# A change to a kernel

A Trainium2 kernel in Tile. Each change is traced through the code before it is run; then its result is given, and at the end why.

## The inputs

From the reference program:

~~~python
D_MODEL = 1024
BATCH = 1
SEQ = 1024
DEPTH = 1
HGRN_EXPAND = 128
HGRN_WIDTH = D_MODEL
HGRN_HEADS = HGRN_WIDTH // HGRN_EXPAND
HGRN_HEAD_V = HGRN_WIDTH // HGRN_HEADS
HGRN_CHUNK = 16
POOL_WINDOWS = (2, 4, 8, 16)
POOL_GROUPS = len(POOL_WINDOWS)
POOL_WIDTH = D_MODEL
POOL_GROUP_DIM = POOL_WIDTH // POOL_GROUPS
D_FF = 4 * D_MODEL
IN_COLS = 4 * HGRN_WIDTH + POOL_WIDTH + 2 * D_MODEL
DEEPNORM_ALPHA = (2.0 * DEPTH) ** 0.25
DEEPNORM_BETA = (8.0 * DEPTH) ** -0.25
LN_EPS = 1e-5
RMS_EPS = 1e-6
kernel_name = "hgrn2_multiscale_pool_gated_hybrid_deepnorm"
_drawn_inputs = setup_inputs
def setup_inputs(seed: int = 0) -> dict:
    key = jax.random.key(seed)
    ks = jax.random.split(key, 15)
    f32 = jnp.float32
    nrm = lambda k, s: jax.random.normal(k, s, f32)
    return {
        "x": nrm(ks[0], (BATCH, SEQ, D_MODEL)),
        "w_in": nrm(ks[1], (DEPTH, D_MODEL, IN_COLS)) * D_MODEL ** -0.5,
        "lb_logits": nrm(ks[2], (DEPTH + 1, HGRN_WIDTH)) * 0.5,
        "hgrn_norm_g": 1.0 + 0.05 * nrm(ks[3], (DEPTH, HGRN_WIDTH)),
        "w_a": nrm(ks[4], (DEPTH, HGRN_WIDTH, D_MODEL)) * HGRN_WIDTH ** -0.5,
        "w_pool": nrm(ks[5], (DEPTH, POOL_GROUPS, POOL_GROUP_DIM, POOL_GROUP_DIM)) * POOL_GROUP_DIM ** -0.5,
        "pool_scale": 1.0 + 0.05 * nrm(ks[6], (DEPTH, POOL_WIDTH)),
        "w_out": nrm(ks[7], (DEPTH, D_MODEL, D_MODEL)) * (D_MODEL ** -0.5) * DEEPNORM_BETA,
        "ln1_g": 1.0 + 0.05 * nrm(ks[8], (DEPTH, D_MODEL)),
        "ln1_b": 0.02 * nrm(ks[9], (DEPTH, D_MODEL)),
        "w_up": nrm(ks[10], (DEPTH, D_MODEL, D_FF)) * D_MODEL ** -0.5,
        "w_down": nrm(ks[11], (DEPTH, D_FF, D_MODEL)) * (D_FF ** -0.5) * DEEPNORM_BETA,
        "ln2_g": 1.0 + 0.05 * nrm(ks[12], (DEPTH, D_MODEL)),
        "ln2_b": 0.02 * nrm(ks[13], (DEPTH, D_MODEL)),
    }
def setup_inputs(seed=0):
    import zlib
    import numpy as np
    out = dict(_drawn_inputs(seed))
    spreads = {}
    factors = {'lb_logits': 6.24, 'hgrn_norm_g': 8.0, 'pool_scale': 4.593, 'ln1_b': 2.727, 'ln2_b': 2.755}
    for name, (base, spread) in spreads.items():
        noise = np.random.default_rng([zlib.crc32(name.encode()), seed]).standard_normal(out[name].shape)
        drawn = base * np.exp(spread * noise) if base else spread * noise
        out[name] = __import__('jax').numpy.asarray(drawn.astype(out[name].dtype))
    for name, factor in factors.items():
        out[name] = (out[name] * factor).astype(out[name].dtype)
    return out
~~~

## The kernel

This version passes the check below. Parts that the changes do not touch are left out, as marked.

~~~python
import math
from contextlib import ExitStack, contextmanager, nullcontext
import concourse.bass as bass
import concourse.tile as tile
from concourse import mybir
from concourse.masks import make_identity
from concourse._compat import with_exitstack
F32 = mybir.dt.float32
F32R = mybir.dt.float32r
U32 = mybir.dt.uint32
AF = mybir.ActivationFunctionType
ALU = mybir.AluOpType
# ... lines 13 to 20 left out
CH = HALF // P
# ... lines 22 to 66 left out
):
    nc = tc.nc
    V, A, G, PE = nc.vector, nc.scalar, nc.gpsimd, nc.tensor
# ... lines 70 to 76 left out
    stat = ctx.enter_context(tc.tile_pool(name="stat", bufs=1))
# ... lines 78 to 87 left out
    hg_tags = ["hg", "sc"]
    def ps_tile(tag="pj", bufs=4):
        if tag == "hg":
            hg_tags.append(hg_tags.pop(0))
            tag, bufs = hg_tags[-1], 1
        return pp.tile([P, HALF], F32, tag=tag, name=nm("ps_" + tag), bufs=bufs)
    def f(t):
        return t.bitcast(F32)
    def mm3(ps, terms):
        n = len(terms)
        for i, (wh, wl, xh, xl) in enumerate(terms):
            PE.matmul(ps, wh, xh, start=i == 0, stop=False)
            PE.matmul(ps, wh, xl, start=False, stop=False)
            PE.matmul(ps, wl, xh, start=False, stop=i == n - 1)
    def split_act(src):
        t = act_tile()
        hi, lo = t[:, 0], t[:, 1]
        A.copy(hi, src)
        V.tensor_sub(lo, src, f(hi))
        return hi, lo
    def split(src, tile_of):
        hi, lo = tile_of(), tile_of()
        A.copy(hi, src)
        V.tensor_sub(lo, src, f(hi))
        return hi, lo
    def split_into(t, src):
        hi = A.copy(t[:, 0], src)
        return V.tensor_sub(t[:, 1], src, f(t[:, 0])), hi
    ident = const.tile([P, P], F32, name="ident")
    make_identity(nc, ident)
    cmask = const.tile([P, 2, P], F32, name="cmask")
    G.memset(cmask, 1.0)
    G.affine_select(
        out=cmask[:, 0], in_=cmask[:, 0], compare_op=ALU.is_ge, fill=0.0, base=0,
        pattern=[[1, P]], channel_multiplier=-1,
    )
    for b in range(4):
        part = cmask[b * 32 : (b + 1) * 32, 1]
        G.affine_select(
            out=part, in_=part, compare_op=ALU.is_ge, fill=0.0, base=-32 * (3 - b),
            pattern=[[1, P]], channel_multiplier=-1,
        )
    eps_rms = const.tile([P, 1], F32, name="eps_rms")
    G.memset(eps_rms, RMS_EPS)
    eps_ln = const.tile([P, 1], F32, name="eps_ln")
    G.memset(eps_ln, LN_EPS)
    inv_n = const.tile([P, HALO], F32, name="inv_n")
    for i in range(HALO):
        G.memset(inv_n[:, i : i + 1], 1.0 / (i + 1))
    r = [None] * 8
    xp = {name: [None] * CH for name in ("a11", "a12", "a22", "s1", "s2", "s3", "s4")}
    made_last, made_hi, made_kp = {}, {}, {}
    @contextmanager
    def behind_parts(name):
        with tc.issue_after(made_last[name]), tc.issue_after(made_hi[name]):
            yield
    def transposed(tiles, off, kp, tag):
        ps = ps_tile(tag, 4 if tag == "pj" else 2)
        for c in range(CH):
            done = PE.transpose(ps[:, c * P : (c + 1) * P], tiles[c][:, off + kp * P : off + (kp + 1) * P], ident)
        return ps, done.ins
    def in_parts(name, kp, src):
        xp[name][kp] = act_tile()
        made_last[name], made_hi[name] = made_kp[name, kp] = [i.ins for i in split_into(xp[name][kp], src)]
    xt = [[None] * CH for _ in range(3)]
    def minus_sum(out, a, b):
        V.scalar_tensor_tensor(out, a, -1.0, b, ALU.mult, ALU.subtract)
    def first_tokens(name, *tags):
        for kp in range(CH):
            ps, _ = transposed(r[:CH], HALF if name == "a12" else 0, kp, tags[kp % len(tags)])
            in_parts(name, kp, ps)
# ... lines 159 to 165 stand in the diff
            t, x = act_tile(), xt[right][kp]
# ... lines 167 to 173 stand in the diff
        for kp in range(CH):
            if name in ("s3", "a22"):
                ps, done = transposed(r[CH:], HALF if name == "a22" else 0, kp, tags[kp % len(tags)])
                turned.append(done)
                if normal:
                    t = s[kp] if name == "s3" else half_act()
                    normed(t, ps, kp + CH * (name == "a22"))
                    ps = t
            if name == "s3":
                V.tensor_sub(s[kp], a11[kp], ps)
            elif name == "s1":
                V.tensor_add(a11[kp], s[kp], a11[kp])
            elif name == "s4":
                V.tensor_sub(a12[kp], a12[kp], s[kp])
            in_parts(name, kp, dict(s3=s, s2=s, s1=a11, s4=a12)[name][kp] if name != "a22" else ps)
            if name == "a22":
                V.tensor_sub(s[kp], ps, s[kp])
        return turned
    def prod(ps, w, name, first):
        wh, wl = w
        for k in range(CH):
            th, tl = xp[name][k][:, 0], xp[name][k][:, 1]
            with tc.high_priority(PRIO_WHOLE) if k else nullcontext():
# ... lines 197 to 203 stand in the diff
        rows_of = src[kh * HALF : (kh + 1) * HALF, :].rearrange("(k p) c -> p k c", p=P)
        done = nc.sync.dma_start(out=t, in_=rows_of[:, :, c : c + t.shape[2]])
        return t, done
    def wide_blocks(src, c1, tile_of):
        raw = [wide_block(src, kh, c1, tile_of().rearrange("p k n c -> p k (n c)"))[0] for kh in range(2)]
        return [raw[kh][:, :, n * P : (n + 1) * P] for kh in range(2) for n in range(2)]
    def loaded_blocks(src, c1, c2, done=None):
        raw = {}
        for i in ((0, 0), (1, 0), "t", (0, 1), (1, 1)):
            raw[i] = block_tile(), None
            if i != "t":
                raw[i] = wide_block(src, i[0], (c1, c2)[i[1]], raw[i][0])
        if done is not None:
            done.append(raw[1, 1][1])
        return [raw[i][0] for i in ((0, 0), (0, 1), (1, 0), (1, 1), "t")]
    def w_tile():
        return wq.tile([P, CH, P], F32R, tag="w", name=nm("w"), bufs=NW)
    hi_of, lo_of, last_act, last_add = [], [], [None], [None]
    def w_part(src):
        hi, lo = w_tile(), w_tile()
        hi_of.append(A.copy(hi, src).ins)
        lo_of.append(V.tensor_sub(lo, src, f(hi)).ins)
        return hi, lo
    @contextmanager
    def behind_weight(n=-1):
        with tc.issue_after(hi_of[n]), tc.issue_after(lo_of[n]):
            yield
    def noted(i):
        last_act[0] = i.ins
        return i
    def behind_act():
        return tc.issue_after(last_act[0])
    def behind_add():
        return tc.issue_after(last_add[0])
    n_c = [0]
    def c_wide(short=None):
        n_c[0] += short is None
        pool, n = (wq, 2) if (n_c[0] % 3 == 0 if short is None else short) else (ca, 4)
        return pool.tile([P, HALF + 2 * HALO], F32, tag="c", name=nm("c"), bufs=n)[:, : HALO + HALF]
    spare = []
    def c_tile(short=None):
        return spare.pop() if spare else c_wide(short)[:, HALO:]
    def c_soon():
        return c_tile(True)
    def c_late():
        return c_tile(False)
    def pair(raw, rooms, takes, pz_tag="pj", twin=False, pc_tag="pj", turned=False):
        b11, b12, b21, b22, t = raw if len(raw) == 5 else (*raw, None)
        c, ps = {}, {}
        def copied(room, ps):
            t = room()
            noted(A.copy(t, ps))
            return t
        def added(t, ps):
            last_add[0] = V.tensor_add(t, t, ps).ins
            return t
        def make_t3():
            c["t"] = block_tile() if t is None else t
            V.tensor_sub(c["t"], b22, b12)
        def t3():
            if twin:
                make_t3()
            return w_part(c["t"])
        def t2():
            if not twin:
                make_t3()
                make_t2()
            return w_part(b12)
        def make_t2():
            if turned:
# ... lines 274 to 276 left out
        def t4():
            if twin:
                make_t2()
            if turned:
# ... lines 281 to 284 left out
        def t1():
            if turned:
# ... lines 287 to 290 left out
        def p1(w):
            ps["a"] = ps_tile()
            prod(ps["a"], w, "a11", True)
            c[11] = copied(rooms[0], ps["a"])
        def p2(w):
            if pz_tag == "pj":
                ps["z"] = ps_tile()
            ps["c"] = ps_tile(pc_tag, 4 if pc_tag == "pj" else 2)
            prod(ps["c"], w, "a12", True)
        def p7(w):
            if pz_tag != "pj":
                ps["z"] = ps_tile(pz_tag, 2)
            prod(ps["z"], w, "s3", True)
            with tc.high_priority(PRIO):
                takes[0](added(c[11], ps["c"]))
                c[22] = copied(rooms[2], ps["z"])
        def p6(w):
            prod(ps["a"], w, "s2", False)
            with tc.high_priority(PRIO):
                c[21] = copied(rooms[1], ps["a"])
                if twin:
                    takes[2](added(c[21], ps["z"]))
        def p4(w):
            prod(ps["z"], w, "a22", False)
            if not twin:
                with tc.high_priority(PRIO):
                    takes[2](added(c[21], ps["z"]))
        def p5(w):
            prod(ps["a"], w, "s1", False)
            with tc.high_priority(PRIO):
                takes[3](added(c[22], ps["a"]))
        def p3(w):
            prod(ps["a"], w, "s4", False)
            with tc.high_priority(PRIO):
                takes[1](ps["a"])
        def t0():
            return w_part(b11)
        def b_21():
            return w_part(b21)
        def b_22():
            return w_part(b22)
        middle = (
            ((t3, p7), (t4, p4), (t2, p6), (t1, p5)) if twin else ((t2, p6), (t3, p7), (t1, p5), (t4, p4))
        )
        return tuple(
            ((operand,), ((operand, product),)) for operand, product in ((t0, p1), (b_21, p2), *middle, (b_22, p3))
        )
    turning = [iter(())]
    def run(*pairs, made=(), behind=()):
        for i, steps in enumerate(zip(*pairs)):
            made_now = list(made[i]) if made else []
            if made_now:
                made_now.pop(0)()
            with tc.issue_after(made_last[behind[i]]) if behind and behind[i] else nullcontext():
                ws = [{operand: operand() for operand in operands} for operands, _ in steps]
            for n in range(len(ws[0])):
                if made_now:
                    made_now.pop(0)()
                for w, (_, products) in zip(ws, steps):
                    operand, product = products[n]
                    product(w[operand])
                    next(turning[0], None)
    pending = []
    def finish_pending():
        while pending:
            pending.pop(0)()
    def run_ahead(steps):
        for (operand,), ((_, product),) in steps:
            w = operand()
            finish_pending()
            def product_and_turn(product=product, w=w):
                product(w)
# ... lines 363 to 376 stand in the diff
        with behind_parts("s3"):
            run(third[:1])
        run(*(p[3 : 5] for p in pairs), made=made[1:], behind=behind[1:])
        run(third[1:2])
        run(*(p[5 :] for p in pairs), made=made[3:], behind=behind[3:])
    def row_tile():
        return w_tile().rearrange("p k c -> p (k c)")
    def dram(name, width=HALF):
        return hd.tile([P, width], F32, tag=name, name=name)
    vd = [[dram(f"v{u}_{nh}", CH * HALF) for nh in range(2)] for u in range(2)]
    ca = ctx.enter_context(tc.tile_pool(name="ca", bufs=4, reuse_waits="tile"))
    wq = w_scope.enter_context(tc.tile_pool(name="wq", bufs=1, side="right", reuse_waits="tile"))
    with tc.tile_pool(name="xr", bufs=8, side="right", reuse_waits="tile") as xr:
        prm_r = xr.tile([48, P], F32, tag="prm", name="prm_r", bufs=1)
        nc.scalar.dma_start(out=prm_r[0:16, :], in_=lb_logits.rearrange("l (j p) -> (l j) p", p=P))
        nc.scalar.dma_start(out=prm_r[16:24, :], in_=hgrn_norm_g[0].rearrange("(j p) -> j p", p=P))
        nc.scalar.dma_start(out=prm_r[24:32, :], in_=pool_scale[0].rearrange("(j p) -> j p", p=P))
        nc.scalar.dma_start(out=prm_r[32:40, :], in_=ln1_g[0].rearrange("(j p) -> j p", p=P))
        nc.scalar.dma_start(out=prm_r[40:48, :], in_=ln1_b[0].rearrange("(j p) -> j p", p=P))
        prm = const.tile([P, 64], F32, name="prm")
        ps = ps_tile("hg", 2)
        def idle_products(n):
            for _ in range(n):
                done = PE.matmul(ps[:, P : 2 * P], ident, ident, start=True, stop=True)
            return done.ins
        g_col, pscale = prm[:, 16:24], prm[:, 24:32]
        gain_of, bias_of = ([prm[:, n + k : n + k + 1] for k in range(KT)] for n in (32, 40))
        lb = const.tile([P, 8], F32, name="lb")
        one_lb = const.tile([P, 8], F32, name="one_lb")
        e01 = const.tile([P, 16], F32, name="e01")
        x_rows = [xr.tile([P, CH, D], F32, name=f"x{u}", bufs=1) for u in range(2)]
        for t in range(8):
            r[t] = x_rows[t // CH][:, t % CH]
        xt[:] = (
            [xr.tile([P, HALF], F32, name=f"xt{i}", bufs=1) for i in range(CH)],
            [r[c][:, :HALF] for c in range(CH)], [r[c][:, HALF:] for c in range(CH)],
        )
        def load_x(u, w):
            rows_of = x2[u * HALF : (u + 1) * HALF, w].rearrange("(t p) c -> p t c", p=P)
            return nc.sync.dma_start(out=x_rows[u][:, :, w], in_=rows_of)
        def act_rows():
            return [f(act_tile()) for _ in range(2)]
        def wide_rows():
            return [xr.tile([P, CH, HALF], F32, tag="b", name=nm("b"), bufs=1)]
        def raw_tile_rows():
            return [block_tile((1, HALF)) for _ in range(4)]
        def load_block(tiles, kh, nh, ks=None):
            n = CH // len(tiles)
            for i, t in enumerate(tiles):
                k0, k1 = ks or (i * n, i * n + n)
                rows_of = w_in[kh * HALF + k0 * P : kh * HALF + k1 * P, 2 * D + nh * HALF : 2 * D + (nh + 1) * HALF]
                nc.sync.dma_start(out=t[:, k0:k1] if ks else t, in_=rows_of.rearrange("(k p) c -> p k c", p=P))
        def rows_of_block(tiles):
            return [t[:, k] for t in tiles for k in range(CH // len(tiles))]
        blocks = b11, b22, b21, b12 = wide_rows(), raw_tile_rows(), act_rows(), act_rows()
        for k0, k1 in ((0, 1), (1, 2), (2, 4)):
            load_x(0, slice(k0 * P, k1 * P))
            load_block(b11, 0, 0, (k0, k1))
        load_x(0, slice(HALF, D))
        load_block(b21, 1, 0)
        load_x(1, slice(0, HALF))
        load_block(b22, 1, 1)
        load_block(b12, 0, 1)
        last_x = load_x(1, slice(HALF, D))
        b11, b22, b21, b12 = (rows_of_block(t) for t in blocks)
        def parts(rows):
            return [split(row, row_tile) for row in rows]
        def three(ps, w, name, k, c, first):
            t = slice(c * P, (c + 1) * P)
            th, tl = xp[name][k][:, 0, t], xp[name][k][:, 1, t]
            PE.matmul(ps, th, w[k][0], start=first, stop=False, skip_group_check=True)
            PE.matmul(ps, th, w[k][1], start=False, stop=False, skip_group_check=True)
            PE.matmul(ps, tl, w[k][0], start=False, stop=k == CH - 1, skip_group_check=True)
# ... lines 450 to 457 left out
        def by_rows(w, name, take):
            for c in range(CH):
                ps = ps_tile("hg", 2)
# ... lines 461 to 481 left out
        def take_p4(c, ps):
            c21[c] = r[CH + c][:, HALF:]
            taken["a22", c] = V.tensor_add(c21[c], c22[c], ps).ins
        def take_p6(c, ps):
            made_last["p6"] = taken["s2", c] = V.tensor_add(c21[c], c21[c], ps).ins
# ... lines 487 to 495 left out
        def first_turned(kp, tag):
            banks[kp], done = transposed(r[:CH], 0, kp, tag)
            in_parts("a11", kp, banks[kp])
            return done
        def row_parts(kp, behind):
            lo_done, hi_done = made_kp["a11", behind]
            with tc.issue_after(lo_done), tc.issue_after(hi_done):
                w.extend(parts([b11[kp]]))
        def first_products(k, cs):
            th, tl = xp["a11"][k][:, 0], xp["a11"][k][:, 1]
            for t, wk in ((th, w[k][0]), (th, w[k][1]), (tl, w[k][0])):
                for c in cs:
                    done = PE.matmul(
                        chain[c], t[:, c * P : (c + 1) * P], wk, start=k == 0 and t is th and wk is w[k][0],
                        stop=k == CH - 1 and t is tl, skip_group_check=True,
                    )
            return done.ins
# ... lines 513 to 516 left out
        turned = first_turned(0, "tr")
        with tc.issue_after(turned):
            done = idle_products(IDLE_PRODUCTS[1])
        with tc.issue_after(done):
            done = first_products(0, (0, 1))
        with tc.issue_after(done):
            first_turned(1, "tr")
            row_parts(1, 0)
            first_products(0, (2, 3))
            done = PE.transpose(ps[:, 0:48], prm_r, ident[0:48, 0:48]).ins
        V.tensor_copy(prm[:, 0:48], ps[:, 0:48])
        with tc.issue_after(done):
            done = first_products(1, (0, 1))
        with tc.issue_after(done):
            first_turned(2, "hg")
            row_parts(2, 2)
            first_turned(3, "hg")
# ... lines 534 to 538 left out
        with behind_parts("a11"):
# ... lines 540 to 546 left out
            V.tensor_scalar(one_lb, lb, -1.0, 1.0, ALU.mult, ALU.add)
# ... lines 548 to 550 left out
        with tc.issue_after(done):
            first_tokens("a12", "tr")
# ... lines 553 to 556 left out
        with behind_parts("a11"):
            w = parts(b21)
        second_tokens("s3", "tr")
# ... lines 560 to 564 left out
        second_tokens("a22", "tr")
        c22_rooms = iter(r[CH:])
        by_rows(w, "s3", copied(c22, lambda: next(c22_rooms)[:, :HALF]))
        with behind_parts("s3"):
# ... lines 569 to 572 left out
        second_tokens("s2")
# ... lines 574 to 576 left out
        with tc.issue_after(taken["a22", 1]):
            second_tokens("s1")
        onto_chain(w, "s2", False, take_p6)
        with tc.issue_after(taken["a22", 1]):
# ... lines 581 to 587 left out
        with tc.issue_after(taken["s2", 1]):
            second_tokens("s4")
        onto_chain(w, "s1", False, take_p5)
        with behind_parts("s1"):
            w = parts(b22)
        onto_chain(w, "s4", False, take_p3)
# ... lines 594 to 599 left out
    osd = {name: [dram(f"{name}_{kp}") for kp in range(CH)] for name in ("s1", "s2", "s3", "s4")}
# ... lines 601 to 605 left out
        raw = [block_tile((HALF,)) for _ in range(2)]
# ... lines 607 to 614 left out
    def o_operand(name, queue=None):
        where = dict(a11=lambda kp: od[kp][0], a12=lambda kp: od[kp + CH][0], a22=lambda kp: od[kp + CH][1])
        for kp in range(CH):
# ... lines 618 to 621 left out
            if queue is None:
                last_load[0] = load.ins
            split_into(xp[name][kp], t)
    FIRST = {(0, 0): ("s3", "s2", "s4"), (0, 1): ("s1",), (1, 0): (), (1, 1): ()}
    ONTO = {(0, 0): (), (0, 1): ("s3", "s2", "s4"), (1, 0): ("s4",), (1, 1): ("s2", "s1", "s4")}
# ... lines 627 to 637 left out
    with tc.tile_pool(name="tmp", bufs=1, side="right", reuse_waits="tile") as tmp:
# ... lines 639 to 651 left out
        def small(tag, shape, bufs=2):
# ... lines 653 to 655 left out
        def head_inputs(h, behind=()):
# ... lines 657 to 666 left out
            def take_q(u):
                def take(src):
                    t = qs[u] = tt("q")
                    noted(A.activation(t, src, AF.Sigmoid))
                    V.scalar_tensor_tensor(t, src, QSCALE, t, ALU.mult, ALU.mult)
                return take
            with tc.issue_after(last_x.ins) if not h else nullcontext():
# ... lines 674 to 680 left out
            else:
                run(steps, behind=behind)
# ... lines 683 to 711 left out
        held, pool_parts = [None, None], []
        def pool_products():
# ... lines 714 to 727 left out
            def parts(g, u, raw, pods):
                with behind_weight():
# ... lines 730 to 732 left out
                    for t in pods:
                        hi, lo = row_tile(), row_tile()
                        pool_parts[:] = A.copy(hi, t).ins, V.tensor_sub(lo, t, f(hi)).ins
# ... lines 736 to 742 left out
            for n, (g, u) in enumerate(todo):
                if n + 2 < len(todo):
                    soon.append(load(*todo[n + 2]))
                wh, wl = w_parts[g]
                for i in (0, 1) if g < CH - 1 else (1, 0):
# ... lines 748 to 753 left out
                    ps = ps_tile("tr", 2)
                    mm3(ps, [(wh[:, c, w], wl[:, c, w], *pl[c]) for c in range(2)])
# ... lines 756 to 758 left out
                    else:
                        V.scalar_tensor_tensor(t, ps, pscale[:, j : j + 1], t, ALU.mult, ALU.mult)
# ... lines 761 to 770 left out
        def pooled(g):
            j, win = 2 * g, WINDOWS[g]
            def mean(c, u):
                for lo in (QUARTER, 0):
# ... lines 775 to 786 left out
                    V.scalar_tensor_tensor(pv[:, n:], cur[:, n:], 1.0 / win, pv[:, n:], ALU.mult, ALU.subtract)
# ... lines 788 to 833 left out
        class Half:
            def __init__(self, h, u, before):
                self.h, self.u, self.before = h, u, before
            def prepare(self):
# ... lines 838 to 840 left out
                for i in range(2):
                    w = slice(i * QUARTER, (i + 1) * QUARTER)
                    V.tensor_tensor_scan(fd[:, w], first_of, ft[:, w], 1.0, ALU.max, ALU.mult)
# ... lines 844 to 846 left out
                V.tensor_tensor_scan(
                    to_end[:, HALF - 2 : QUARTER - 1 : -1], ft[:, HALF - 1 : QUARTER : -1], first_of[:, 1:],
                    1.0, ALU.mult, ALU.max,
                )
                V.tensor_tensor_scan(
                    to_end[:, QUARTER - 1 :: -1], ft[:, QUARTER : 0 : -1], first_of, 0.0, ALU.mult, ALU.max,
# ... lines 853 to 914 left out
            def turn_keys(self):
                n = CH - self.u
                pt = ps_tile("tr", 2)
                for c in range(n):
                    PE.transpose(pt[:, chunk(c)], self.ke[:, chunk(c)], ident)
                self.ket = tt("tH")
                A.copy(self.ket[:, : n * P], pt[:, : n * P])
            def scores(self):
                def score(part, lo, keys, queries):
                    PE.matmul(sc[part : part + 32, lo : lo + queries.shape[-1]], keys, queries, start=True, stop=True)
# ... lines 925 to 949 left out
            def states(self):
                n = CH - self.u
                ds = ps_tile("hg", 2)
                for c in range(n):
                    PE.matmul(ds[:, chunk(c)], self.ket[:, chunk(c)], self.v[:, c], start=True, stop=True)
                self.st = tt("st")
                for c in range(n):
# ... lines 957 to 959 left out
                    else:
                        V.scalar_tensor_tensor(o, prev, self.dec[:, c : c + 1], ds[:, chunk(c)], ALU.mult, ALU.add)
            def load(self):
                self.v = values(self.h, self.u)
            def outputs(self):
                self.og = loaded(ogd[self.h][self.u], lambda: tt("og"))
                o = ps_tile("hg", 2)
                for c in range(CH):
                    w, prev = chunk(c), self.prev(c)
                    PE.matmul(o[:, w], att[:, c], self.v[:, c], start=True, stop=prev is None)
                    if prev is not None:
                        PE.matmul(o[:, w], self.qi[:, w], prev, start=False, stop=True)
# ... lines 972 to 983 left out
            def turn_outputs(self):
                pt = ps_tile("tr", 2)
                for c in range(CH):
                    PE.transpose(pt[:, chunk(c)], self.on[:, chunk(c)], ident)
                gain = (g_neg if self.u else g_col)[:, self.h : self.h + 1]
                V.scalar_tensor_tensor(self.og, pt, gain, self.og, ALU.mult, ALU.mult)
# ... lines 990 to 1042 left out
        with tc.manual_schedule(engines={mybir.EngineType.PE}):
# ... lines 1044 to 1071 left out
        def gated(j, u, park):
            def take(src):
                with tc.issue_after(last_load[0]):
# ... lines 1075 to 1080 left out
            return mg.tile([P, CH, 2, P], F32, tag="raw", name=nm("raw"), bufs=3)
        def a_pair(p):
            cols = 2 * p * P, (2 * p + 1) * P
            raw = loaded_blocks(w_a, *cols) if p in (0, 3) else wide_blocks(w_a, cols[0], mg_raw)
            if p == 1:
                raw[0], _ = wide_block(w_a, 0, cols[0], block_tile())
            room = mg_tile("room", 6)
            takes = [gated(2 * p + i, u, p < 2) for u in range(2) for i in range(2)]
            return pair(raw, (room, room, room), takes, "hg", True, turned=True)
        def split_tokens(srcs):
            return [split_act(t) for t in srcs]
        def split_rows(srcs, tile_of):
            made = []
            for src in srcs:
                t, (hi, lo) = c_tile(), tile_of()
                nc.gpsimd.dma_start(out=t, in_=src)
                A.copy(hi, t)
                V.tensor_sub(lo, t, f(hi))
                made.append((hi, lo))
            return made
        def act_parts():
            t = act_tile()
            return t[:, 0], t[:, 1]
        def tokens(u, kh):
            return merged[u][kh * CH : kh * CH + CH]
        out_ops = {}
        def split_a11():
            out_ops["p1"] = [split_tokens(tokens(0, 0))]
        def make_s3():
            for k in range(CH):
                V.tensor_sub(merged[1][k], merged[0][k], merged[1][k])
        def split_b11():
            out_ops["p1"].append(split_rows(out_rows_of(0, 0), act_parts))
        def split_b21():
            out_ops["p2"] = [split_rows(out_rows_of(1, 0), act_parts)]
        names = ("a11", "a12", "s3", "a22", "s2", "s1", "s4", None)
        two = [a_pair(p) for p in range(2)]
        def step(i):
            if i == 0:
                with behind_weight(-3):
                    o_operand(names[1], nc.gpsimd)
            elif names[i + 1]:
                o_operand(names[i + 1])
            run(*(p[i : i + 1] for p in two))
        with tc.issue_after(pool_parts[0]), tc.issue_after(pool_parts[1]):
            o_operand("a11", nc.gpsimd)
        for i in range(2):
            step(i)
    pk_scope = ExitStack()
    pk.append(pk_scope.enter_context(tc.tile_pool(name="pk", bufs=1, side="right", reuse_waits="tile")))
    for i in range(2, 7):
        step(i)
    two = [a_pair(p) for p in range(2, 4)]
    then = split_a11, make_s3, split_b11, split_b21, lambda: None, lambda: None, lambda: None
    for i, after in enumerate(then):
        run(*(p[i : i + 1] for p in two))
        after()
    mg_scope.close()
    rows = rows_scope.enter_context(tc.tile_pool(name="rows", bufs=8, reuse_waits="tile"))
    def ln_params(tile_of, *srcs):
        out = []
        for src in srcs:
            out.append(tile_of())
            nc.scalar.dma_start(out=out[-1], in_=src.to_broadcast([P, D]))
        return out
    NP = FF // P // 2
    hid = [[hd.tile([P, HALF], F32, tag=f"h{i}_{s}", name=f"h{i}_{s}") for s in range(7)] for i in range(NP)]
# ... lines 1148 to 1153 stand in the diff
        for c in range(CH):
            t = u * CH + c
            if r[t] is None:
                r[t] = rows.tile([P, D], F32, tag="rows", name=nm("r"))
                if u:
                    parts_of_row[t] = stat.tile([P, 2, 6], F32, tag="lst", name=nm("lst"), bufs=CH)
                else:
                    sums[t] = stat.tile([P, 4], F32, tag="sums", name=nm("sums"), bufs=CH)
                nc.sync.dma_start(out=r[t], in_=x2[t * P : (t + 1) * P, :])
            ps, w = chains[chain][c], slice(c * P, (c + 1) * P)
            for k, ((xh, xl), (wh, wl)) in enumerate(zip(xs, ws)):
                PE.matmul(ps, xh[:, w], wh, start=fresh and k == 0, stop=False, skip_group_check=True)
                PE.matmul(ps, xh[:, w], wl, start=False, stop=False, skip_group_check=True)
                PE.matmul(ps, xl[:, w], wh, start=False, stop=k == CH - 1, skip_group_check=True)
            y = r[t][:, nh * HALF : (nh + 1) * HALF]
            scale = 1.0 if (t, nh) in begun else ALPHA
            begun.add((t, nh))
            with tc.high_priority(PRIO):
                if whole and u:
                    V.scalar_tensor_tensor(y, y, scale, ps, ALU.mult, ALU.add)
                    with tc.high_priority(PRIO_NORM):
                        V.bn_stats(parts_of_row[t][:, nh], y)
                elif whole:
                    V.scalar_tensor_tensor(y, y, scale, ps, ALU.mult, ALU.add, accum_out=sums[t][:, nh : nh + 1])
                else:
                    V.scalar_tensor_tensor(y, y, scale, ps, ALU.mult, ALU.add)
            if then:
                with tc.high_priority(PRIO_NORM):
                    then(t)
    def norm_row(t):
        y, mv = r[t], sums[t] if t < CH else stat.tile([P, 4], F32, tag="lmv", name=nm("lmv"), bufs=4)
        if t < CH:
            V.tensor_scalar(mv[:, 2:3], mv[:, 0:1], mv[:, 1:2], -1.0 / D, ALU.add, ALU.mult)
            A.activation(junk, y, AF.Square, bias=mv[:, 2:3], accum_out=mv[:, 3:4])
            A.activation(mv[:, 3:4], mv[:, 3:4], AF.Sqrt, bias=eps_ln, scale=1.0 / D)
            V.reciprocal(mv[:, 3:4], mv[:, 3:4])
            V.tensor_mul(mv[:, 2:3], mv[:, 2:3], mv[:, 3:4])
        else:
# ... lines 1192 to 1198 stand in the diff
            nc.sync.dma_start(out=nd[t][:, w], in_=y[:, w])
    def row_parts():
        return row_tile(), row_tile()
    r = [None] * 8
    s2 = [half_act() for _ in range(CH)]
    for k in range(CH):
        V.tensor_sub(s2[k], merged[1][CH + k], merged[1][k])
    out_product("p1", 1, True, 0, 0, False)
    out_ops["p2"].insert(0, split_tokens(tokens(0, 1)))
    out_ops["p6"] = split_tokens(s2), split_rows(out_td["t2"], row_parts)
    out_product("p2", 0, True, 0, 0, True)
    for k in range(CH):
        V.tensor_add(merged[0][k], s2[k], merged[0][k])
    out_ops["p5"] = split_tokens(tokens(0, 0)), split_rows(out_td["t1"], act_parts)
    out_product("p6", 1, False, 1, 0, False)
    for k in range(CH):
        V.tensor_sub(merged[0][CH + k], merged[0][CH + k], s2[k])
    out_ops["p3"] = split_tokens(tokens(0, 1)), split_rows(out_rows_of(1, 1), row_parts)
    out_product("p5", 1, False, 1, 1, False)
    out_ops["p7"] = split_tokens(tokens(1, 0)), split_rows(out_td["t3"], act_parts)
    out_product("p3", 1, False, 0, 1, True, norm_row)
    out_ops["p4"] = split_tokens(tokens(1, 1)), split_rows(out_td["t4"], act_parts)
    out_product("p7", 0, True, 1, 1, True)
# ... lines 1222 to 1228 stand in the diff
        rows_of = w_down[b * M * 2 * P : (b + 1) * M * 2 * P, :].rearrange("(n s p) c -> s p n c", s=2, p=P)
        def load(s, n, behind):
            with tc.issue_after(behind.ins):
                nc.sync.dma_start(out=out[s][:, n : n + 2], in_=rows_of[s][:, n : n + 2])
        return [lambda behind, s=s, n=n: load(s, n, behind) for s in range(2) for n in range(0, M, 2)]
    with tc.tile_pool(name="up", bufs=1, side="right", reuse_waits="tile") as up:
        n_c[0] = 0
        def c_wide(short=None):
            n_c[0] += 1
            pool, n = ((ca, 4), (up, 4), (ca, 4), (up, 4), (wq, 2))[n_c[0] % 5]
            return pool.tile([P, HALF + 2 * HALO], F32, tag="c", name=nm("c"), bufs=n)[:, : HALO + HALF]
        def up_raw_tile():
            return up.tile([P, CH, 2, P], F32, tag="raw", name=nm("raw"), bufs=2)
        def relu2(t, src):
            A.activation(t, src, AF.Relu)
            A.activation(t, t, AF.Square)
            return t
        def units(i, raw):
            h = [None] * 4
            def put(slot, t):
                nc.sync.dma_start(out=hid[i][slot], in_=t)
            def take(n):
                def take(src):
                    h[n] = relu2(c_tile() if n == 1 else src, src)
                return take
            def last(src):
                take(1)(src)
                h11, h12, h21, h22 = h
                s1 = c_tile()
                V.tensor_add(s1, h21, h22)
                put(4, s1)
                put(3, h22)
                V.tensor_sub(h21, h11, h21)
                put(5, h21)
                put(0, h11)
                s2 = c_tile()
                V.tensor_sub(s2, s1, h11)
                put(2, s2)
                s4 = c_tile()
                V.tensor_sub(s4, h12, s2)
                put(1, h12)
                put(6, s4)
            return pair(raw, (c_tile,) * 3, (take(0), last, take(2), take(3)), "hg", i < 2, "tr" if i == 2 else "pj")
        blocks = loaded_blocks(w_up, 0, P), wide_blocks(w_up, 2 * P, up_raw_tile)
        pairs = [units(i, raw) for i, raw in enumerate(blocks)]
# ... lines 1274 to 1280 stand in the diff
            nc.sync.dma_start(out=raw[2 * kh + n], in_=rows_of)
        third = units(2, raw)
        with tc.issue_after(turned[3]):
            run(pairs[1][:1])
        run_second(pairs, third)
        spare[:] = [*xt[2], *(r[t][:, HALF:] for t in range(CH, 8))]
        run(third[2:])
        spare.clear()
        rows_scope.close()
        res_scope = ExitStack()
        res = res_scope.enter_context(tc.tile_pool(name="res", bufs=1, reuse_waits="tile"))
        g1, b1 = ln_params(lambda: res.tile([P, D], F32, tag="ln", name=nm("ln"), bufs=2), ln1_g, ln1_b)
        def residual_row(t):
            y = res.tile([P, D], F32, tag="y", name=nm("y"), bufs=3)
            nc.gpsimd.dma_start(out=y, in_=nd[t])
            for i in range(2):
                w = slice(i * HALF, (i + 1) * HALF)
                V.tensor_mul(y[:, w], y[:, w], g1[:, w])
                V.tensor_add(y[:, w], y[:, w], b1[:, w])
            nc.gpsimd.dma_start(out=xd[t], in_=y)
        for i in range(3, NP):
            done = []
            raw = loaded_blocks(w_up, i * 2 * P, i * 2 * P + P, done)
            if i == NP - 2:
                res_scope.close()
                fw = ctx.enter_context(tc.tile_pool(name="fw", bufs=1, reuse_waits="tile"))
                ws0 = [fw.tile([P, M, D], F32, tag="draw", name=nm("draw"), bufs=2) for _ in range(2)]
            if i == NP - 2:
                for part in down_rows(0, ws0):
                    part(done[0])
            run(units(i, raw))
            if 0 <= i - 5 < 8:
                residual_row(i - 5)
        def high_low(tile_of):
            return tile_of(), tile_of()
        hf = [f(act_tile()) for _ in range(2)]
        dh = [high_low(act_tile) for _ in range(4)]
        dw = [high_low(act_tile) for _ in range(4)]
        t1, t2 = f(act_tile()), [f(act_tile()) for _ in range(2)]
        touched, h_load = set(), []
        def turn(ring):
            ring.append(ring.pop(0))
            return ring[-1]
        def add_to(t, n, ps):
            y = r[t][:, n * HALF : (n + 1) * HALF]
            if (t, n) not in touched:
                V.scalar_tensor_tensor(y, y, ALPHA, ps, ALU.mult, ALU.add)
                touched.add((t, n))
            else:
                V.tensor_add(y, y, ps)
        def quarters(ws, g):
            return [ws[s][:, g * 2 : g * 2 + 2, n * HALF : (n + 1) * HALF] for s in range(2) for n in range(2)]
        def parts(hi, lo, src):
            A.copy(hi, src)
            V.tensor_sub(lo, src, f(hi))
            return hi, lo
        steps = (
            ("p1", 0, 1, True, (0, 0)), ("p7", 5, 0, True, (1, 1)), ("p6", 2, 1, False, (1, 0)),
            ("p4", 3, 0, False, (1, 0)), ("p5", 4, 1, False, (1, 1)), ("p3", 6, 1, False, (0, 1)),
            ("p2", 1, 0, True, (0, 0)),
        )
        NBLK = NP // M
        banks = [[ps_tile() for _ in range(CH)], [ps_tile(tag, 2) for tag in ("hg", "hg", "tr", "tr")]]
        ws = ws0
        def down_operands(b, name, slot):
            ops = []
            for g in range(2):
                h, (hh, hl), (wh, wl) = turn(hf), turn(dh), turn(dw)
# ... lines 1349 to 1360 left out
                ops.append((*parts(hh, hl, h), *parts(wh, wl, src)))
            return ops
        def down_tile(ops, chain, fresh, c):
            ps = banks[1 - chain][c]
            w = slice(c * P, (c + 1) * P)
            for n in range(M):
                hh, hl, wh, wl = (t[:, n % 2] for t in ops[n // 2])
                PE.matmul(ps, hh[:, w], wh, start=fresh and n == 0, stop=False, skip_group_check=True)
                PE.matmul(ps, hh[:, w], wl, start=False, stop=False, skip_group_check=True)
                PE.matmul(ps, hl[:, w], wh, start=False, stop=n == M - 1, skip_group_check=True)
# ... lines 1371 to 1377 left out
        name, slot, chain, fresh, (u, nh) = steps[0]
# ... lines 1379 to 1382 left out
        for c, ps in done:
            add_to(c, nh, ps)
    def last_norm(t):
        mv = stat.tile([P, 4], F32, tag="lmv", name=nm("lmv"), bufs=4)
        junk = dr.tile([P, D], F32, tag="junk", name=nm("junk"))
        A.activation(junk, r[t], AF.Copy, accum_out=mv[:, 3:4])
        A.activation(mv[:, 0:1], mv[:, 3:4], AF.Copy, scale=-1.0 / D)
        A.activation(junk, r[t], AF.Square, bias=mv[:, 0:1], accum_out=mv[:, 1:2])
        A.activation(mv[:, 2:3], mv[:, 1:2], AF.Sqrt, bias=eps_ln, scale=1.0 / D)
        V.scalar_tensor_tensor(r[t], r[t], mv[:, 0:1], g2, ALU.add, ALU.mult)
        V.reciprocal(mv[:, 2:3], mv[:, 2:3])
        V.scalar_tensor_tensor(r[t], r[t], mv[:, 2:3], b2, ALU.mult, ALU.add)
        nc.sync.dma_start(out=out2[t * P : (t + 1) * P, :], in_=r[t])
    def end_norm(t, mv, z, *parts):
        y, junk = r[t], dr.tile([P, D], F32, tag="junk", name=nm("junk"))
        V.tensor_scalar(mv[:, 2:3], mv[:, 0:1], mv[:, 1:2], -1.0 / D, ALU.add, ALU.mult)
        A.activation(junk, y, AF.Square, bias=mv[:, 2:3], accum_out=mv[:, 3:4])
        A.activation(mv[:, 3:4], mv[:, 3:4], AF.Sqrt, bias=eps_ln, scale=1.0 / D)
        V.scalar_tensor_tensor(z, y, mv[:, 2:3], g2, ALU.add, ALU.mult)
        V.reciprocal(mv[:, 3:4], mv[:, 3:4])
        for w, eng in zip(parts, (nc.sync, nc.scalar, nc.sync)):
            V.scalar_tensor_tensor(z[:, w], z[:, w], mv[:, 3:4], b2[:, w], ALU.mult, ALU.add)
# ... lines 1405 to 1417 left out
        for i, (name, slot, chain, fresh, (u, nh)) in enumerate(steps):
# ... lines 1419 to 1441 left out
    for i, c in ((0, 0), (0, 1), (1, 0), (1, 1), (0, 2), (1, 2), (0, 3), (1, 3)):
        _, _, chain, fresh, (_, nh) = ends[i]
        ps = down_tile(ops[i], chain, fresh, c)
        with tc.high_priority(PRIO) if c == CH - 1 else nullcontext():
            y = r[c][:, nh * HALF : (nh + 1) * HALF]
            V.scalar_tensor_tensor(y, y, 1.0, ps, ALU.mult, ALU.add, accum_out=sums[c][:, i : i + 1])
# ... lines 1448 to 1474 left out
~~~

## The check

Each version is built for the chip and then run in the instruction-level simulator with its race detector on. The run must end, and the outputs must be finite and agree with the reference within bounds. A version can fail by a data race, a semaphore race, a deadlock, NaN or inf, wrong values, a read of memory that it has not written, or a refusal by the build. The simulator fills memory that was never written with NaN and refuses most reads of bytes that still belong to an earlier tile. Tile gives a tile its slot at its first write; tiles of one tag take their slots in the order in which the code first writes them, while other ready work may be reordered; a deadlock over slots is found when the kernel is built.

## Change 1, to the kernel above

~~~diff
--- before.py
+++ after.py
@@ -159,7 +159,7 @@
             A.copy(xt[name == "a12"][kp], ps)
     def normed(out, ps, col):
         return A.activation(out, ps, AF.Identity, bias=bias_of[col], scale=gain_of[col])
-    def first_normed(name, *tags):
+    def first_normed(name, *tags, behind=None):
         right = name == "a12"
         for kp in range(CH):
             ps, _ = transposed(r[:CH], HALF * right, kp, tags[kp % len(tags)])
@@ -167,7 +167,8 @@
             xp[name][kp] = t
             made_hi[name] = normed(t[:, 0], ps, CH * right + kp).ins
             V.tensor_scalar(x, ps, gain_of[CH * right + kp], bias_of[CH * right + kp], ALU.mult, ALU.add)
-            made_last[name] = V.tensor_sub(t[:, 1], x, f(t[:, 0])).ins
+            with tc.issue_after(behind) if behind else nullcontext():
+                made_last[name] = V.tensor_sub(t[:, 1], x, f(t[:, 0])).ins
     def second_tokens(name, *tags, normal=False):
         a11, a12, s = xt
         turned = []
@@ -197,7 +198,10 @@
                 PE.matmul(ps, wh[:, k], th, start=first and k == 0, stop=False, skip_group_check=True)
             with tc.high_priority(PRIO_WHOLE):
                 PE.matmul(ps, wh[:, k], tl, start=False, stop=False, skip_group_check=True)
-                PE.matmul(ps, wl[:, k], th, start=False, stop=k == CH - 1, skip_group_check=True)
+                last_product[0] = PE.matmul(
+                    ps, wl[:, k], th, start=False, stop=k == CH - 1, skip_group_check=True
+                ).ins
+    last_product = [None]
     def block_tile(shape=(CH, P)):
         return wq.tile([P, *shape], F32, tag="raw", name=nm("raw"), bufs=6)
     def wide_block(src, kh, c, t):
@@ -363,14 +367,14 @@
                 next(turning[0], None)
             pending.append(product_and_turn)
     def run_second(pairs, third):
-        def later(name, tag=None, after=None):
+        def later(name, tag=None, after=None, added=False):
             def made():
-                with tc.issue_after(made_last[after]) if after else nullcontext():
+                with tc.issue_after(last_add[0] if added else made_last[after]) if after else nullcontext():
                     second_tokens(name, tag, normal=True)
             return made
         made = (
             (lambda: None, later("a22", "tr")), (later("s2", after="s3"),), (later("s1", after="s2"),),
-            (later("s4", after="s1"),), (),
+            (lambda: None, later("s4", after="s1")), (),
         )
         behind = (None, "s3", None, None, None)
         run(*(p[2 : 3] for p in pairs), made=made, behind=behind)
@@ -1148,6 +1152,7 @@
     nd, xd = ([hd.tile([P, D], F32, tag=f"{n}{t}", name=f"{n}{t}") for t in range(8)] for n in ("n", "x"))
     junk = f(act_tile()).rearrange("p a b -> p (a b)")
     chains = [[ps_tile(tag, 2) for tag in ("hg", "hg", "tr", "tr")], [ps_tile() for _ in range(CH)]]
+    scaled = [None]
     begun, sums, parts_of_row = set(), [None] * 8, {}
     def out_product(name, chain, fresh, u, nh, whole, then=None):
         xs, ws = out_ops[name]
@@ -1192,7 +1197,7 @@
             V.bn_aggr(mv[:, 0:2], parts_of_row[t])
             A.activation(mv[:, 3:4], mv[:, 1:2], AF.Sqrt, bias=eps_ln)
             V.reciprocal(mv[:, 3:4], mv[:, 3:4])
-            V.tensor_scalar(mv[:, 2:3], mv[:, 0:1], mv[:, 3:4], -1.0, ALU.mult, ALU.mult)
+            scaled[0] = V.tensor_scalar(mv[:, 2:3], mv[:, 0:1], mv[:, 3:4], -1.0, ALU.mult, ALU.mult).ins
         for i in range(2 if t == 7 else 1):
             w = slice(i * HALF, (i + 1) * HALF) if t == 7 else slice(0, D)
             A.activation(y[:, w], y[:, w], AF.Identity, bias=mv[:, 2:3], scale=mv[:, 3:4])
@@ -1222,7 +1227,7 @@
     xt[:] = [r[c][:, HALF:] for c in range(CH)], [c_tile() for _ in range(CH)], [r[c][:, :HALF] for c in range(CH)]
     first_normed("a12", "pj")
     out_product("p4", 0, False, 1, 0, True, norm_row)
-    first_normed("a11", "pj")
+    first_normed("a11", "pj", behind=scaled[0])
     pk_scope.close()
     M = 4
     def down_rows(b, out):
@@ -1274,7 +1279,8 @@
         run(pairs[0][1:2])
         run(pairs[1][1:2])
         run(pairs[0][:1])
-        turned = second_tokens("s3", "tr", "hg", normal=True)
+        with tc.issue_after(last_product[0]):
+            turned = second_tokens("s3", "tr", "hg", normal=True)
         raw = [r[CH + n][:, :HALF].rearrange("p (k c) -> p k c", c=P) for n in range(4)]
         for kh, n in ((0, 0), (1, 0), (1, 1), (0, 1)):
             rows_of = w_up[kh * HALF : (kh + 1) * HALF, (4 + n) * P : (5 + n) * P].rearrange("(k p) c -> p k c", p=P)
~~~

### Trace

1. The hunks in order.
   - `first_normed` gains `behind=None`.
   - Its `V.tensor_sub(t[:, 1], x, f(t[:, 0]))` may be traced inside `tc.issue_after(behind)`. It touches the act tiles and `made_last`.
   - `prod` stores its last matmul in `last_product[0]`, and the cell is created after `prod`.
   - `run_second`: `later` gains `added`. The `s4` entry becomes `(lambda: None, later("s4", after="s1"))`.
   - `scaled = [None]` is created before `out_product`.
   - `norm_row` stores its VectorE `tensor_scalar` in `scaled[0]`.
   - `first_normed("a11", "pj", behind=scaled[0])`.
   - `second_tokens("s3", "tr", "hg", normal=True)` is wrapped in `tc.issue_after(last_product[0])`. It uses tags `tr` (2 banks) and `hg`/`sc` (1 bank each).

2. Arithmetic first. No operand, shape, dtype or tag changes in any hunk. The matmul in `prod` keeps `stop=k == CH - 1` and its operands. `tensor_scalar` keeps `-1.0, ALU.mult, ALU.mult`. Thus the only things that can differ are issue order and the trace place of the `s4` making.

3. `last_product` is read by a closure. Is it bound when `prod` first runs? `last_product = [None]` stands directly behind `prod`, at function level, before `block_tile` and before any `pair` is built. `matmul(...).ins` is a form already used (`done.ins` in `idle_products`). For k = 0, 1, 2, 3 the cell is overwritten and ends on the `wl[:, 3]` matmul. Bound, and of the right kind.

4. What does the cell hold at the `s3` site? The lines before it are `run(pairs[0][1:2])`, `run(pairs[1][1:2])`, `run(pairs[0][:1])`. The last one is step 0, `t0` with `p1`, whose product is `prod(ps["a"], w, "a11", True)`. So the cell holds the k = 3 matmul of pair 0's `a11` product, a TensorE instruction. The block adds edges only to instructions on that engine: the 16 transposes of `r[CH:]`, 4 kp by 4 c. VectorE and ScalarE work inside is untouched.

5. Can those edges close a cycle? The suspicion is that the p1 product needs something the transposes produce. It needs `xp["a11"]`, made by `first_normed("a11")`, the w tiles of `b11`, and one `pj` bank for `ps["a"]`. The two `p2` products before it hold one `pj` bank each in `ps["c"]`, and `first_normed`'s `pj` tiles are drained by `normed` and `tensor_scalar`. So the third `pj` tile in this group waits only on earlier readers. The transposes write `tr`, `hg`/`sc`, whose former users are `chains[0]`, drained by the adds of `p4`. Nothing in p1 reads `s3`. The edge points backward and is acyclic.

6. The following code has `with tc.issue_after(turned[3]): run(pairs[1][:1])`. The chain on TensorE is now p1 of pair 0, transposes, p1 of pair 1. That agrees with the trace order, so the two edges do not oppose each other.

7. `scaled[0]`: is it `None` or stale when the call evaluates it? The order is `out_product("p4", 0, False, 1, 0, True, norm_row)`, then `first_normed("a11", ...)`. In `p4`, u = 1, so t = 4, 5, 6, 7, and `then(t)` runs for each. `norm_row` takes the `else` branch for t >= CH, where the store is made. The last is t = 7. The argument is evaluated after that call, so it is row 7's `tensor_scalar` on VectorE, the same engine as the `tensor_sub`.

8. Can row 7's `tensor_scalar` wait for the delayed subtraction? It reads `mv` from `bn_aggr`, `Sqrt`, `reciprocal`; these need row 7's `y`, finished by the adds of `p4` and earlier products. The `lmv` tag has 4 slots for rows 4 to 7, and `lst` has CH. `p4` reads `out_ops["p4"]`, prepared before `out_product("p7")`. `first_normed("a12")` stands between p7 and p4 and carries no `behind`. No input of row 7 comes from `xp["a11"]`.

9. Does the late subtraction starve a slot? For kp = 0 the PSUM tile is read by `normed` and by `tensor_scalar`, neither held by `behind`, so `pj` banks free as before. The held instruction reads x and `t[:, 0]`, and writes `t[:, 1]`. x is `xt[0][kp]`, that is `r[kp][:, HALF:]`. The next overwrite of it (`s1` in `second_tokens`) follows in trace and is tracked by tile access history. Act tiles are first written by `normed` in unchanged order.

10. Does the hold remove any data wait? `issue_after` only adds a NoSync edge; the read of `t[:, 0]` from ScalarE and of x from VectorE keep the dependencies recorded by the tracker. The Trainium skill's VectorE page warns that a same-engine read-after-write needs a semaphore; that semaphore still comes from the recorded dependency between `tensor_scalar` and `tensor_sub`.

11. `later(..., added=False)`: no entry passes `added=True`, so the conditional picks `made_last[after]`, as before. `last_add[0]` is never evaluated there.

12. The `s4` entry by hand. `run(*(p[5 :] ...), made=made[3:], behind=behind[3:])`. i = 0: `made_now` has two entries; the first pop is the no-op. Operands: `t1` of both pairs, giving four w tiles. The n = 0 loop: the second pop makes `s4`, then `p5` of both pairs. i = 1: `made[4]` is `()`, operands `b_22`, then `p3` reads `xp["s4"]`. `twin` is true for i < 2, so step 5 is `p5` and step 6 is `p3`. The parts exist before the first reader.

13. Is `s4` made before something that wanted the old `a12`? It does `V.tensor_sub(a12[kp], a12[kp], s[kp])` on xt. The p5 operands touch raw, `c["t"]` and w tiles only. `s[kp]` is `s2` form here, since `s1` and `s4` do not change s. Values are equal to those of the earlier order.

14. Slots for the move: the w tiles of `t1` were already next in tag `w`, and `s4` writes no w tile; the four act tiles keep their order after `s1`, and no act tile is allocated by `t1`. Moving their first writes later, with p5 still behind, adds no holder. The `after="s1"` edge has its target from i = 1 of the earlier run. `len(ws[0])` is 1, so the second pop happens exactly once.

15. Forecast. The riskiest new ordering is the TensorE edge of the `s3` transposes onto pair 0's `a11` product, along with the VectorE hold on row 7. Both point to instructions traced earlier whose inputs and slots do not rest on the held work, as steps 5 and 8 show. The moved `s4` making still stands before `p3`. Bytes, banks and operands are unchanged, so a pass is expected; a slot effect in the left-out lines is the only remainder.

Verdict before the run: it passes the check (chance of passing: 94 in 100).

### Result

The version passed the check.

## Why change 1 passed

A near version deadlocked:

~~~text
DeadlockException: Deadlock detected!
Tile c_1739_9199 (needed by I-9200, InstTensorCopy from kernel.py::259) is waiting for a slot of tag 'c' of pool 'wq' (bufs=2); all of that tag's slots are held by c_1668_8817, c_1671_8820.
Tile c_1761_9321 (needed by I-9322, InstTensorCopy from kernel.py::259) is waiting for a slot of tag 'c' of pool 'ca' (bufs=4); all of that tag's slots are held by c_1669_8818, c_1670_8819, c_1720_9110, c_1743_9218.
Tile raw_1829_9745 (needed by I-9746, InstDMACopy from kernel.py::209) is waiting for a slot of tag 'raw' of pool 'wq' (bufs=6); all of that tag's slots are held by raw_1799_9583, raw_1800_9585, raw_1801_9587, raw_1802_9588, raw_1803_9590, raw_1828_9743.
[cut]
~~~

From that version to this one:

~~~diff
--- before.py
+++ after.py
@@ -375,5 +375,5 @@
         made = (
             (lambda: None, later("a22", "tr")), (later("s2", after="s3"),), (later("s1", after="s2"),),
-            (lambda: None, later("s4", after="s1", added=True)), (),
+            (lambda: None, later("s4", after="s1")), (),
         )
         behind = (None, "s3", None, None, None)
~~~

The easiest place to break was the making of `s4`, now traced after the `t1` operands. Four tiles of tag `c` hang on it. `xt[:]` places `[c_tile() for _ in range(CH)]` at index 1, which `second_tokens` unpacks as `a12`, and `V.tensor_sub(a12[kp], a12[kp], s[kp])` is in `s4`. Their slots are not free until `s4` has used them.

The near version put `s4` behind `last_add[0]`. With `twin` true for pairs 0 and 1, the last add traced before that point is pair 1's `takes[2](added(c[21], ps["z"]))` in `p6`. That add needs `c[21] = copied(rooms[1], ps["a"])`, which needs a `c` slot.

The message shows `c_1739_9199` waiting in `wq`, both slots held by `c_1668_8817` and `c_1671_8820`, and `ca` partly held by `c_1669_8818` and `c_1670_8819`. These four consecutive names are likely the `xt[1]` tiles, and the waiting `InstTensorCopy` a room copy. So the copy waits for `s4`, `s4` for the add, and the add for a copy.

`later("s4", after="s1")` orders `s4` behind `made_last["s1"]`, a subtraction in `in_parts` that needs no room copy. The cycle is open. The rule, that a slot is taken at first write and held until the former tile is done, comes from the stated check and the message.

The trace in hindsight. The forecast was right, but the trace did not see the main risk. Step 11 correctly found that no entry passes `added=True`, and step 12 followed `s4` to its place before `p3`. Neither asked which `c` slots wait for `s4`.

Step 15 is false: "The riskiest new ordering is the TensorE edge of the `s3` transposes". The one-line change of the `s4` edge turned a build deadlock into a pass.

Step 14 counted `w` and act tiles only and left out the four `c` tiles of `xt[1]`. Step 13 on the `t1` operands, and step 14 on act slots, rested partly on left-out lines. The pass settles those doubts and the slot doubts of steps 5, 8 and 9 for the build and simulator. The chip is not run.

To carry over. When an `issue_after` edge or a later trace place delays an operand's making, list the tiles whose last use is in that making, and check that the edge's target does not itself need a slot of their tag that cannot come free until that making is done.
